# A change to a kernel

A Trainium2 kernel in Tile for eight cores. Each change is traced through the code before it is run; then its result is given, and at the end why.

## The inputs

From the reference program:

~~~python
D_MODEL = 1024
BATCH = 1
SEQ = 1024
DEPTH = 1
HEAD_DIM = 64
ATTN_HEADS = 8
ATTN_KV_HEADS = 2
ATTN_GROUP = ATTN_HEADS // ATTN_KV_HEADS
RET_HEADS = 8
ATTN_WIDTH = ATTN_HEADS * HEAD_DIM
KV_WIDTH = ATTN_KV_HEADS * HEAD_DIM
RET_WIDTH = RET_HEADS * HEAD_DIM
MIX_WIDTH = ATTN_WIDTH + RET_WIDTH
IN_PROJ = ATTN_WIDTH + 2 * KV_WIDTH + 4 * RET_WIDTH
WINDOW = 128
BLOCK = 128
RET_CHUNK = 128
ROPE_THETA = 10000.0
D_FF = -(-8 * D_MODEL // (3 * 256)) * 256
EPS = 1e-6
NEG_INF = -1e30
kernel_name = "hymba_swa_retention_encoder_block"
_drawn_inputs = setup_float32
def setup_float32(seed: int = 0) -> dict:
    key = jax.random.key(0)
    ks = jax.random.split(key, 16)
    f32 = jnp.float32
    nrm = lambda k, shape, fan_in: jax.random.normal(k, shape, f32) * fan_in ** -0.5
    base_decay = np.log(1.0 - 2.0 ** (-5.0 - np.arange(RET_HEADS))).astype(np.float32)
    base_decay = jnp.asarray(base_decay)[None, :]
    return {
        "x": jax.random.normal(ks[0], (BATCH, SEQ, D_MODEL), f32),
        "attn_norm_w": 1.0 + 0.02 * jax.random.normal(ks[1], (DEPTH, D_MODEL), f32),
        "w_in": nrm(ks[2], (DEPTH, D_MODEL, IN_PROJ), D_MODEL),
        "q_norm_w": 1.0 + 0.02 * jax.random.normal(ks[3], (DEPTH, HEAD_DIM), f32),
        "k_norm_w": 1.0 + 0.02 * jax.random.normal(ks[4], (DEPTH, HEAD_DIM), f32),
        "attn_sink": 0.5 * jax.random.normal(ks[5], (DEPTH, ATTN_HEADS), f32),
        "ret_log_decay_fwd": base_decay * (1.0 + 0.05 * jax.random.normal(ks[6], (DEPTH, RET_HEADS), f32)),
        "ret_log_decay_bwd": base_decay * (1.0 + 0.05 * jax.random.normal(ks[7], (DEPTH, RET_HEADS), f32)),
        "ret_norm_w": 1.0 + 0.02 * jax.random.normal(ks[8], (DEPTH, RET_WIDTH), f32),
        "w_out": nrm(ks[9], (DEPTH, MIX_WIDTH, D_MODEL), MIX_WIDTH),
        "ffn_norm_w": 1.0 + 0.02 * jax.random.normal(ks[10], (DEPTH, D_MODEL), f32),
        "w_gate": nrm(ks[11], (DEPTH, D_MODEL, D_FF), D_MODEL),
        "w_up": nrm(ks[12], (DEPTH, D_MODEL, D_FF), D_MODEL),
        "w_down": nrm(ks[13], (DEPTH, D_FF, D_MODEL), D_FF),
    }
def setup_float32(seed=0):
    import zlib
    import numpy as np
    out = dict(_drawn_inputs(seed))
    spreads = {}
    factors = {'attn_norm_w': 2.84,
     'q_norm_w': 8.0,
     'k_norm_w': 8.0,
     'attn_sink': 8.0,
     'ret_norm_w': 6.842,
     'ffn_norm_w': 4.222}
    for name, (base, spread) in spreads.items():
        noise = np.random.default_rng([zlib.crc32(name.encode()), seed]).standard_normal(out[name].shape)
        drawn = base * np.exp(spread * noise) if base else spread * noise
        out[name] = __import__('jax').numpy.asarray(drawn.astype(out[name].dtype))
    for name, factor in factors.items():
        out[name] = (out[name] * factor).astype(out[name].dtype)
    return out
def setup_inputs():
    return {k: jnp.asarray(v).astype(jnp.bfloat16) for k, v in setup_float32(0).items()}
~~~

## The kernel

This version passes the check below. Parts that the changes do not touch are left out, as marked.

~~~python
from contextlib import ExitStack
import numpy as np
import ml_dtypes
from concourse import bass, mybir
from concourse.libnrt import PhysicalAddress, get_dma_mask_from_physical, logical_to_physical_core_id
BF = mybir.dt.bfloat16
F32 = mybir.dt.float32
ALL = [list(range(8))]
ACTF = mybir.ActivationFunctionType
OP = mybir.AluOpType
AX = mybir.AxisListType
EPS = 1e-6
# ... lines 13 to 20 left out
C_E1D, C_E2D, C_EX = 0, 128, 256
C_T = 384
C_ROPE = 420
C_MASK = C_ROPE + 512
C_N = C_MASK + 768
def _tables():
# ... lines 27 to 30 left out
    for c in range(8):
# ... lines 32 to 63 left out
        halo = [2 * q - 1, 2 * q + 2]
# ... lines 65 to 80 left out
def _peers(arm):
    base = arm.logical - arm.logical % 8
    return arm.logical % 8, [logical_to_physical_core_id(base + r, arm.node_id_4, trn_type="TRN2") for r in range(8)]
def _mask(ph, src, dst):
    return 0xFFFF if src == dst else get_dma_mask_from_physical(ph[src], ph[dst])
def _send(cc, ph, rank, to, src, dst, sem):
    pa = PhysicalAddress.from_phys(ph[to])
    cc.remote_dma_fused([bass.RemoteDMATransfer(
        dma_engine_mask=_mask(ph, rank, to), srcs=[src],
        dsts=[bass.Dst(dst, rid=pa.rid, pnc=pa.pnc, write_sem=sem.sem)])])
def swap_with_sibling(tc, cc, r, dst, src):
    for arm in tc.SwitchCoreId([mybir.EngineType.Pool], n=256):
# ... lines 93 to 107 stand in the diff
    btab = nc.inline_tensor(bt_np, name="btab")
    ftab = nc.inline_tensor(ft_np.reshape(8, 128, 256), name="ftab")
    itab = nc.inline_tensor(np.eye(128).astype(ml_dtypes.bfloat16), name="itab")
    x, out = ins["x"], outs[0]
    def after(a, b):
        tc.add_manual_dep(a.ins, b.ins.name, mybir.DependencyInfo(
            mybir.DependencyClass.Sync, mybir.DependencyReason.DATA), reason="load pacing")
    with tc.sbuf_pool(name="sb", bufs=1) as sb, tc.sbuf_pool(name="wk", bufs=2) as wk, \
            tc.psum_pool(name="ps", bufs=1) as ps, ExitStack() as stack:
        def mm(nm="mm"):
            return ps.tile([128, 512], F32, name="mm", tag="mm", bufs=6)
        def tp():
            return ps.tile([128, 1024], BF, name="tp", tag="tp", bufs=2)
        nrow = sb.tile([16, 128], BF, name="nrow")
        idn_t = sb.tile([128, 128], BF, name="idn")
# ... lines 123 to 127 left out
        ff = sb.tile([128, 2, 2, 64], F32, name="ff")
        dec = sb.tile([128, 3, 4], BF, name="dec")
        tb = sb.tile([128, C_N], BF, name="tb")
        wkv = sb.tile([128, 8, 512], BF, name="wkv", tag="wkv")
        qkw = sb.tile([128, 2, 64], BF, name="qkw")
        wq = sb.tile([128, 8, 512], BF, name="wq", tag="wq")
        wrg = sb.tile([128, 8, 256], BF, name="wrg", tag="wrg")
        rnw = sb.tile([128, 4, 64], BF, name="rnw")
        idn = idn_t[:]
        def ld(out, in_):
            nc.sync.dma_start(out=out, in_=in_)
        ld(xx[:, 0, :], x[0, 0:128, :])
        ld(idn_t[:], itab[:, :])
        ld(xx[:, 1, :], x[0, 128:256, :])
        ld(nrow[0:8, :], ins["attn_norm_w"][0].rearrange("(k p) -> k p", p=128))
        pid = nc.partition_id()
        par = pid % 2
        oth = 1 - par
        nc.scalar.dma_start(out=wak[:, :, 0:64], in_=w_in[:, :, bass.ds(512 + par * 64, 64)])
# ... lines 147 to 162 stand in the diff
        ld(wrg[:], w_in[:, :, bass.ds(2304 + par * 256, 256)])
        ld(tb[:, C_MASK:C_N], tsrc[:, C_MASK:C_N])
        ld(dec[:, 2, :], ins["attn_sink"][0:1, bass.ds(par * 4, 4)].to_broadcast([128, 4]))
        ld(rnw[:].rearrange("p a b -> p (a b)"), ins["ret_norm_w"][0:1, bass.ds(par * 256, 256)].to_broadcast([128, 256]))
        ld(nrow[8:16, :], ins["ffn_norm_w"][0].rearrange("(k p) -> k p", p=128))
        xsel = [xx[:, 0, :], xx[:, 1, :]]
        w_out = ins["w_out"][0]
        wo = [sb.tile([128, 4, 1024], BF, name=f"wo{i}", tag=f"wo{i}") for i in range(2)]
# ... lines 171 to 178 left out
        def load_wo(dep):
            for i, pr in enumerate((par, oth)):
                for hf in range(2):
                    pace(nc.sync.dma_start(out=wo[i][:, 2 * hf:2 * hf + 2, :],
                                           in_=w_out[bass.ds(512 * hf + pr * 256, 256), :].rearrange("(c p) f -> p c f", p=128)), dep)
        GU = [(0, 3), (3, 6), (6, 9), (9, 11)]
        def load_gu(i, dep):
            a, b = GU[i]
            for k in (0, 4):
                for w, nm in ((wg, "w_gate"), (wu, "w_up")):
                    pace(nc.sync.dma_start(out=w[:, k:k + 4, a * 128:b * 128],
                                           in_=ins[nm][0].rearrange("(k p) c -> p k c", p=128)[:, k:k + 4, a * 128:b * 128]), dep)
        def load_wd(dep):
            wd = [None] * 11
            j = 0
            for tag, n in (("wkv", 4), ("wak", 1), ("wq", 4), ("wrg", 2)):
                w = sb.tile([128, n, 1024], BF, name="wd" + tag, tag=tag)
                for a in range(0, n, 2):
                    b = min(n, a + 2)
                    pace(nc.sync.dma_start(out=w[:, a:b, :], in_=ins["w_down"][0, (j + a) * 128:(j + b) * 128, :].rearrange("(k p) c -> p k c", p=128)), dep)
                for i in range(n):
                    wd[j + i] = w[:, i, :]
                j += n
            return wd
        mhalf = sb.tile([128, 16], F32, name="mhalf")
# ... lines 204 to 217 stand in the diff
        wr = sb.tile([128, 2, 2, 2, 64], F32, name="wr")
        def rope_table(eng, i):
            for t in range(2):
                eng.tensor_tensor(out=wr[:, t, i, 0, :], in0=ff[:, t, 0, :], in1=qkw[:, i, :], op=OP.mult)
                eng.tensor_tensor(out=wr[:, t, i, 1, :].rearrange("p (a b) -> p a b", a=2),
                                  in0=ff[:, t, 1, :].rearrange("p (a b) -> p a b", a=2),
                                  in1=qkw[:, i, :].rearrange("p (a b) -> p a b", a=2)[:, ::-1, :], op=OP.mult)
# ... lines 225 to 233 left out
        xT = []
        ss = sb.tile([128, 2], F32, name="ss")
        ms = sb.tile([128, 2], F32, name="ms")
        def bank():
            return ps.tile([128, 1024], BF, name="mmb", tag="mm", bufs=6)
        def x_square(t):
            sq = wk.tile([128, 1024], BF, name="sq", bufs=1)
            nc.scalar.activation(sq[:], xsel[t], ACTF.Square, accum_out=ss[:, t:t + 1])
        x_square(0)
        for t in range(2):
            pa, pb = tp(), bank()
            for k in range(8):
                dst = pa[:, k * 128:(k + 1) * 128] if k < 5 else pb[:, (k - 5) * 128:(k - 4) * 128]
                nc.tensor.transpose(dst, xsel[t][:, k * 128:(k + 1) * 128], idn)
            xo = sb.tile([128, 8, 128], BF, name=f"xT{t}")
            nc.vector.tensor_tensor(out=xo[:, 0:5, :], in0=pa[:, 0:640].rearrange("p (k n) -> p k n", k=5),
                                    in1=nw[:, 0:5].unsqueeze(2).to_broadcast([128, 5, 128]), op=OP.mult)
            for k in (5, 6, 7):
                nc.scalar.activation(xo[:, k, :], pb[:, (k - 5) * 128:(k - 4) * 128], ACTF.Copy, scale=nw[:, k:k + 1])
# ... lines 253 to 271 stand in the diff
        def ea_ops(h):
            nc.scalar.activation(ea[:, h, :], tb[:, C_E1D:C_E1D + 128], ACTF.Copy, scale=L[:, 0, h:h + 1])
            nc.vector.scalar_tensor_tensor(out=ea[:, h, :], in0=tb[:, C_E2D:C_E2D + 128], scalar=L[:, 1, h:h + 1], in1=ea[:, h, :], op0=OP.mult, op1=OP.add)
        def proj(t, w, n):
            p_ = mm()
            for k in range(8):
                nc.tensor.matmul(p_[:, 0:n], lhsT=xT[t][:, k, :], rhs=w[:, k, 0:n], start=k == 0, stop=k == 7)
            return p_
        v4 = lambda a: a.rearrange("p h (a b) -> p h a b", a=2)
        def rope(src, cos, sin, H, dt, nm):
            t1 = wk.tile([128, H, 64], dt, name=nm + "a")
            t2 = wk.tile([128, H, 64], dt, name=nm + "b")
            nc.vector.tensor_tensor(out=t1[:], in0=src, in1=cos.unsqueeze(1).to_broadcast([128, H, 64]), op=OP.mult)
            nc.vector.tensor_tensor(out=v4(t2[:]), in0=v4(src)[:, :, ::-1, :],
                                    in1=sin.rearrange("p (a b) -> p a b", a=2).unsqueeze(1).to_broadcast([128, H, 2, 32]), op=OP.mult)
            return t1, t2
        rope_table(nc.vector, 1)
        pak = [proj(t, wak, 128) for t in range(2)]
# ... lines 290 to 295 left out
        r2 = sb.tile([128, 2], F32, name="r2")
        rsqrt(r2[:], ms[:], 2)
        ep2 = sb.tile([128, 2], F32, name="ep2")
        nc.vector.tensor_scalar_mul(ep2[:], ms[:], EPS)
        rx = [r2[:, t:t + 1] for t in range(2)]
        epsx = [ep2[:, t:t + 1] for t in range(2)]
        kss = sb.tile([128, 2], F32, name="kss")
        kms = sb.tile([128, 2], F32, name="kms")
        ks = []
        for t in range(2):
# ... lines 306 to 331 stand in the diff
            c = C_ROPE + t * 256 + 128
            t1, t2 = rope(krv[:, 0], tb[:, c:c + 64], tb[:, c + 64:c + 128], 4, BF, "rk")
            k2 = sb.tile([128, 4, 64], BF, name=f"rk{t}")
            nc.vector.tensor_tensor(out=k2[:], in0=t1[:], in1=t2[:], op=OP.add)
# ... lines 336 to 409 stand in the diff
            th = wk.tile([128, 256], BF, name="rgt")
            nc.scalar.activation(th[:], prg[t][:, 0:256], ACTF.Tanh, scale=hr2[:, t:t + 1])
            nc.scalar.activation(z[:], prg[t][:, 0:256], ACTF.Copy, scale=hr2[:, t:t + 1])
            pend.append((z, th))
        def gate_pool(t):
            z, th = pend[t]
            zw = wk.tile([128, 256], BF, name="rgw")
            nc.gpsimd.tensor_tensor(out=zw[:], in0=z[:], in1=rnw[:].rearrange("p a b -> p (a b)"), op=OP.mult)
            s_ = sb.tile([128, 4, 64], BF, name=f"sg{t}")
            s2_ = s_[:].rearrange("p a b -> p (a b)")
# ... lines 420 to 445 stand in the diff
            qxi[t] = qx
        rows = lambda h: slice((h % 2) * 64, (h % 2) * 64 + 64)
        def ret_scores(t):
            s2 = [mm(), mm()]
            for h in range(4):
                nc.tensor.matmul(s2[h % 2][:, (h // 2) * 128:(h // 2) * 128 + 128], lhsT=rkT[t][rows(h), h // 2, :], rhs=rqT[t][rows(h), h, :], start=True, stop=True)
            sd = sb.tile([128, 4, 128], BF, name=f"sd{t}")
            for a in range(2):
# ... lines 454 to 482 stand in the diff
            msk, mraw = st
            cm = C_MASK + t * 384
            for h in hs:
                mk = wk.tile([128, 384], F32, name="mk", tag="mk", bufs=6)
                nc.vector.tensor_tensor_reduce(out=mk[:], in0=s4[h][:, 0:384], in1=tb[:, cm:cm + 384], scale=sc[t][:, h:h + 1], scalar=NEG,
                                               op0=OP.add, op1=OP.max, accum_out=mraw[:, h:h + 1])
                msk.append(mk)
            return st
        def attn_shift(t, mraw):
            nm_ = sb.tile([128, 4], F32, name=f"nm{t}")
            nc.vector.scalar_tensor_tensor(out=nm_[:], in0=mraw[:], scalar=-1.0, in1=nsink[:], op0=OP.mult, op1=OP.min)
# ... lines 494 to 527 stand in the diff
            den = sb.tile([128, 4], F32, name=f"den{t}")
            nc.vector.tensor_tensor(out=den[:], in0=ov[:, :, 64], in1=es[:], op=OP.add)
            rd = sb.tile([128, 4], F32, name=f"rd{t}")
            nc.vector.reciprocal(rd[:], den[:])
            nc.vector.tensor_tensor(out=y[:, 0:4, :], in0=ov[:, :, 0:64], in1=rd[:].unsqueeze(2).to_broadcast([128, 4, 64]), op=OP.mult)
# ... lines 533 to 538 left out
        def ret_sq(t, o_):
            sq = wk.tile([128, 4, 64], F32, name="osq", tag="f256", bufs=4)
            nc.scalar.activation(sq[:], h4(o_[:, 0:256]), ACTF.Square)
            return sq
        def ret_norm2(items):
# ... lines 544 to 549 left out
            def rest():
              res = {}
              for t, o_, sq in items:
                og = wk.tile([128, 4, 64], F32, name="og", tag="f256", bufs=4)
                nc.vector.tensor_tensor(out=og[:], in0=h4(o_[:, 0:256]), in1=sg[t][:], op=OP.mult)
                res[t] = (og, rr[:, t])
              return res
            return rest
        def ret_out(t, st, y):
            og, rr = st
            nc.vector.tensor_tensor(out=y[:, 4:8, :], in0=og[:], in1=rr.unsqueeze(2).to_broadcast([128, 4, 64]), op=OP.mult)
        ys = [sb.tile([128, 8, 64], BF, name=f"y{t}") for t in range(2)]
        yTs = [sb.tile([128, 4, 128], BF, name=f"yT{t}") for t in range(2)]
        def y_tr(t, part, eng):
            pt = tp()
# ... lines 565 to 567 left out
            dst = yTs[t][:, 2 * part:2 * part + 2, :]
# ... lines 569 to 577 left out
        def ret_norm(t, o_, sq):
            oss = sb.tile([128, 4], F32, name=f"oss{t}")
            rr = sb.tile([128, 4], F32, name=f"rr{t}")
            nc.vector.tensor_reduce(out=oss[:], in_=sq[:], axis=AX.X, op=OP.add)
            nc.vector.tensor_scalar(out=oss[:], in0=oss[:], scalar1=1.0 / 64, scalar2=EPS, op0=OP.mult, op1=OP.add)
            rsqrt(rr[:], oss[:], 4)
            return rr
        def ret_gate(t, o_):
# ... lines 586 to 601 stand in the diff
                sq = wk.tile([128, 1024], BF, name="sq", bufs=1)
                nc.scalar.activation(sq[:, a:b], hb[:, t, a:b], ACTF.Square, accum_out=hs[:, t, i:i + 1])
            nc.vector.tensor_reduce(out=hm[:, t:t + 1], in_=hs[:, t], axis=AX.X, op=OP.add)
            nc.vector.tensor_scalar(out=hm[:, t:t + 1], in0=hm[:, t:t + 1], scalar1=1.0 / 1024, scalar2=EPS, op0=OP.mult, op1=OP.add)
            rsqrt(hr[:, t:t + 1], hm[:, t:t + 1], 1)
# ... lines 607 to 621 left out
        def ffn_mm(t, js):
            p_ = mm()
            for i, j in enumerate(js):
                for g, w in enumerate((wg, wu)):
                    for k in range(8):
                        last = nc.tensor.matmul(p_[:, (2 * g + i) * 128:(2 * g + i) * 128 + 128], lhsT=w[:, k, j * 128:(j + 1) * 128],
                                                rhs=mT[:, t, k, :], start=k == 0, stop=k == 7)
            return p_, js, last
        def ffn_act(t, st):
            p_, js, _ = st
            n = len(js) * 128
            th = wk.tile([128, 256], F32, name="th")
            nc.scalar.activation(th[:, 0:n], p_[:, 0:n], ACTF.Tanh, scale=0.5)
            ga = wk.tile([128, 256], F32, name="ga")
            nc.vector.scalar_tensor_tensor(out=ga[:, 0:n], in0=th[:, 0:n], scalar=1.0, in1=p_[:, 0:n], op0=OP.add, op1=OP.mult)
            nc.vector.scalar_tensor_tensor(out=actT[:, js[0]:js[0] + len(js), t, :], in0=ga[:, 0:n].rearrange("p (j n) -> p j n", n=128), scalar=0.5,
# ... lines 638 to 723 stand in the diff
        def down(i, t):
            a, b = PIECES[i]
            p_ = mm()
            for j in range(11):
                nc.tensor.matmul(p_[:, 0:b - a], lhsT=actT[:, j, bass.ds(t, 1), :].rearrange("p o n -> p (o n)"), rhs=wd[j][:, a:b], start=j == 0, stop=j == 10)
            return p_
        def sib_part(i):
# ... lines 731 to 733 left out
            swap_with_sibling(tc, cc, cc.sems[i], drs[i][:], dss[i][:])
        def own_part(i):
# ... lines 736 to 742 left out
            gather_to_first(tc, cc, cc.sems[4 + i], gats[i], fin[:])
# ... lines 744 to 753 left out
~~~

## The check

Each version is built for the chip and then run in the instruction-level simulator with its race detector on. The run must end, and the outputs must be finite and agree with the reference within bounds. A version can fail by a data race, a semaphore race, a deadlock, NaN or inf, wrong values, a read of memory that it has not written, or a refusal by the build. The simulator fills memory that was never written with NaN and refuses most reads of bytes that still belong to an earlier tile. Tile gives a tile its slot at its first write; tiles of one tag take their slots in the order in which the code first writes them, while other ready work may be reordered; a deadlock over slots is found when the kernel is built.

## Change 1, to the kernel above

~~~diff
--- before.py
+++ after.py
@@ -93,15 +93,20 @@
         rank, ph = _peers(arm)
         _send(cc, ph, rank, rank ^ 1, src, dst, r)
     cc.wait_inc(r, 16, acquire=[dst])
+def _count(ph, dst, srcs):
+    return sum(bin(_mask(ph, k, dst)).count("1") for k in srcs)
+def exchange(tc, cc, r, dst, moves):
+    for arm in tc.SwitchCoreId([mybir.EngineType.Pool], n=256):
+        rank, ph = _peers(arm)
+        for d, o, i in moves:
+            _send(cc, ph, rank, (rank + d) % 8, i, o, r)
+        cc.wait_inc(r, _count(ph, rank, [(rank - d) % 8 for d, _, _ in moves]), acquire=dst)
 def gather_to_first(tc, cc, r, dst, src):
     for arm in tc.SwitchCoreId([mybir.EngineType.Pool], n=256):
         rank, ph = _peers(arm)
         _send(cc, ph, rank, 0, src, dst[:, rank, :], r)
         if rank == 0:
-            cc.wait_inc(r, sum(bin(_mask(ph, k, 0)).count("1") for k in range(8)), acquire=[dst])
-def all_gather(cc, r, dst, src):
-    cc.remote_dma_broadcast_einops(dst, src, remote_sem=r, repeat="R p f -> S p R f")
-    cc.wait_inc(r, 16, acquire=[dst])
+            cc.wait_inc(r, _count(ph, 0, range(8)), acquire=[dst])
 def kernel(tc, ins, outs):
     nc = tc.nc
     bt_np, ft_np = _tables()
@@ -147,16 +152,15 @@
         nc.scalar.dma_start(out=wak[:, :, 64:128], in_=w_in[:, :, bass.ds(640 + par * 64, 64)])
         nc.scalar.preload_act_table_set("exp_and_others")
         tsrc = btab[bass.ds(pid, 1)].rearrange("o p c -> p (o c)")
-        for i, k in enumerate((0, 4)):
+        for k in (0, 4):
             ld(wkv[:, k:k + 4, 0:256], w_in[:, k:k + 4, bass.ds(1280 + par * 256, 256)])
             ld(wkv[:, k:k + 4, 256:512], w_in[:, k:k + 4, bass.ds(1792 + par * 256, 256)])
-            if i == 0:
-                ld(ff[:].rearrange("p a b c -> p (a b c)"), ftab[bass.ds(pid, 1)].rearrange("o p c -> p (o c)"))
-                ld(qkw[:, 0, :], ins["q_norm_w"][0:1, :].to_broadcast([128, 64]))
-                ld(qkw[:, 1, :], ins["k_norm_w"][0:1, :].to_broadcast([128, 64]))
-                ld(dec[:, 0, :], ins["ret_log_decay_fwd"][0:1, bass.ds(par * 4, 4)].to_broadcast([128, 4]))
-                ld(dec[:, 1, :], ins["ret_log_decay_bwd"][0:1, bass.ds(par * 4, 4)].to_broadcast([128, 4]))
-                ld(tb[:, 0:C_MASK], tsrc[:, 0:C_MASK])
+        ld(ff[:].rearrange("p a b c -> p (a b c)"), ftab[bass.ds(pid, 1)].rearrange("o p c -> p (o c)"))
+        ld(qkw[:, 1, :], ins["k_norm_w"][0:1, :].to_broadcast([128, 64]))
+        ld(dec[:, 0, :], ins["ret_log_decay_fwd"][0:1, bass.ds(par * 4, 4)].to_broadcast([128, 4]))
+        ld(dec[:, 1, :], ins["ret_log_decay_bwd"][0:1, bass.ds(par * 4, 4)].to_broadcast([128, 4]))
+        ld(tb[:, 0:C_MASK], tsrc[:, 0:C_MASK])
+        ld(qkw[:, 0, :], ins["q_norm_w"][0:1, :].to_broadcast([128, 64]))
         for k in (0, 4):
             ld(wq[:, k:k + 4, 0:256], w_in[:, k:k + 4, bass.ds(par * 256, 256)])
             ld(wq[:, k:k + 4, 256:512], w_in[:, k:k + 4, bass.ds(768 + par * 256, 256)])
@@ -204,14 +208,14 @@
         nc.vector.memset(mhalf[:], -0.5)
         def rsqrt(dst, src, n):
             nc.gpsimd.tensor_tensor(out=dst, in0=src, in1=mhalf[:, 0:n], op=OP.pow)
-        ex = sb.tile([128, 388], BF, name="ex")
+        ex = sb.tile([128, 2, 194], BF, name="ex")
         exf = sb.tile([128, 256], BF, name="exf")
-        agk = sb.tile([128, 8, 388], BF, name="agk", tag="agk")
-        agf = sb.tile([128, 8, 256], BF, name="agf")
-        nc.gpsimd.memset(ex[:, 256:388], 1.0)
+        halo = [sb.tile([128, 194], BF, name=f"halo{t}") for t in range(2)]
+        rinp = sb.tile([128, 3, 256], BF, name="rinp")
+        nc.gpsimd.memset(ex[:, :, 192:194], 1.0)
         yTr = [sb.tile([128, 4, 128], BF, name=f"yTr{t}") for t in range(2)]
         mT = sb.tile([128, 2, 8, 128], BF, name="mT")
-        cc = stack.enter_context(tc.collective(replica_groups=ALL, sems=4, shared_outs=[agk[:], agf[:], yTr[0][:], yTr[1][:]]))
+        cc = stack.enter_context(tc.collective(replica_groups=ALL, sems=4, shared_outs=[halo[0][:], halo[1][:], rinp[:], yTr[0][:], yTr[1][:]]))
         stack.enter_context(tc.manual_schedule(engines={mybir.EngineType.PE, mybir.EngineType.DVE, mybir.EngineType.Activation, mybir.EngineType.Pool}))
         bc = lambda i: g9[:, i, :].unsqueeze(2).to_broadcast([128, 4, 64])
         h4 = lambda a: a.rearrange("p (h d) -> p h d", h=4)
@@ -253,19 +257,12 @@
             xT.append(xo)
         x_square(1)
         L = sb.tile([128, 2, 4], F32, name="L")
-        nc.vector.scalar_tensor_tensor(out=L[:], in0=dec[:, 0:2, :], scalar=-1.0, in1=dec[:, 0:2, :], op0=OP.mult, op1=OP.min)
         nsink = sb.tile([128, 4], F32, name="nsink")
         e9 = sb.tile([128, 9, 4], F32, name="e9")
         e9b = sb.tile([128, 9, 4], F32, name="e9b")
-        T = lambda i: tb[:, C_T + 9 * i:C_T + 9 * i + 9].unsqueeze(2).to_broadcast([128, 9, 4])
         g9 = sb.tile([128, 9, 4], F32, name="g9")
         lr = sb.tile([128, 2, 4], F32, name="lr")
-        nc.vector.tensor_tensor(out=e9[:], in0=T(0), in1=L[:, 0, :].unsqueeze(1).to_broadcast([128, 9, 4]), op=OP.mult)
-        nc.vector.tensor_tensor(out=e9b[:], in0=T(1), in1=L[:, 1, :].unsqueeze(1).to_broadcast([128, 9, 4]), op=OP.mult)
-        nc.vector.tensor_tensor(out=lr[:], in0=L[:], in1=tb[:, C_T + 27:C_T + 29].unsqueeze(2).to_broadcast([128, 2, 4]), op=OP.mult)
-        nc.vector.tensor_tensor(out=e9[:], in0=e9[:], in1=e9b[:], op=OP.add)
-        nc.vector.tensor_tensor(out=lr[:, 0, :], in0=lr[:, 0, :], in1=lr[:, 1, :], op=OP.add)
-        nc.vector.tensor_tensor(out=e9[:], in0=e9[:], in1=T(2), op=OP.add)
+        T = lambda i: tb[:, C_T + 9 * i:C_T + 9 * i + 9].unsqueeze(2).to_broadcast([128, 9, 4])
         DT = sb.tile([128, 4, 128], F32, name="DT")
         XI = sb.tile([128, 4, 128], BF, name="XI")
         ea = sb.tile([128, 4, 128], F32, name="ea")
@@ -306,26 +303,34 @@
             sq = wk.tile([128, 64], F32, name="ksq")
             nc.scalar.activation(sq[:], pak[t][:, 0:64], ACTF.Square, accum_out=kss[:, t:t + 1])
         for t in range(2):
-            nc.scalar.activation(ex[:, 256 + 66 * t:320 + 66 * t], pak[t][:, 64:128], ACTF.Copy, scale=rx[t])
+            t1, t2 = rope(pak[t][:, 0:64].unsqueeze(1), wr[:, t, 1, 0, :], wr[:, t, 1, 1, :], 1, F32, "ak")
+            k_ = wk.tile([128, 64], F32, name="ks")
+            nc.vector.tensor_tensor(out=k_[:], in0=t1[:, 0, :], in1=t2[:, 0, :], op=OP.add)
+            ks.append(k_)
         for t in range(2):
             nc.vector.tensor_scalar(out=kms[:, t:t + 1], in0=kss[:, t:t + 1], scalar1=1.0 / 64, scalar2=epsx[t], op0=OP.mult, op1=OP.add)
         fk = sb.tile([128, 2], F32, name="fk")
         rsqrt(fk[:], kms[:], 2)
         for t in range(2):
-            t1, t2 = rope(pak[t][:, 0:64].unsqueeze(1), wr[:, t, 1, 0, :], wr[:, t, 1, 1, :], 1, F32, "ak")
-            k_ = wk.tile([128, 64], F32, name="ks")
-            nc.vector.tensor_tensor(out=k_[:], in0=t1[:, 0, :], in1=t2[:, 0, :], op=OP.add)
-            ks.append(k_)
-        nc.scalar.activation(g9[:], e9[:], ACTF.Exp)
-        for h in range(4):
-            ea_ops(h)
+            nc.scalar.activation(ex[:, t, 128:192], pak[t][:, 64:128], ACTF.Copy, scale=rx[t])
+        nc.vector.scalar_tensor_tensor(out=L[:], in0=dec[:, 0:2, :], scalar=-1.0, in1=dec[:, 0:2, :], op0=OP.mult, op1=OP.min)
+        nc.vector.tensor_tensor(out=e9[:], in0=T(0), in1=L[:, 0, :].unsqueeze(1).to_broadcast([128, 9, 4]), op=OP.mult)
+        nc.vector.tensor_tensor(out=e9b[:], in0=T(1), in1=L[:, 1, :].unsqueeze(1).to_broadcast([128, 9, 4]), op=OP.mult)
+        nc.vector.tensor_tensor(out=lr[:], in0=L[:], in1=tb[:, C_T + 27:C_T + 29].unsqueeze(2).to_broadcast([128, 2, 4]), op=OP.mult)
+        nc.vector.tensor_tensor(out=e9[:], in0=e9[:], in1=e9b[:], op=OP.add)
+        nc.vector.tensor_tensor(out=lr[:, 0, :], in0=lr[:, 0, :], in1=lr[:, 1, :], op=OP.add)
+        nc.vector.tensor_tensor(out=e9[:], in0=e9[:], in1=T(2), op=OP.add)
         kds = []
         for t in range(2):
             kd = wk.tile([128, 2, 64], BF, name="kd")
             nc.vector.tensor_scalar(out=kd[:], in0=ks[t][:].unsqueeze(1).to_broadcast([128, 2, 64]), scalar1=fk[:, t:t + 1], scalar2=None, op0=OP.mult)
             kds.append(kd)
+        nc.scalar.activation(g9[:], e9[:], ACTF.Exp)
+        rope_table(nc.gpsimd, 0)
         rk, rv, kzs = [], [], []
-        pq = []
+        kps = tp()
+        for t in range(2):
+            nc.tensor.transpose(kps[:, t * 128:(t + 1) * 128], kds[t][:].rearrange("p a d -> p (a d)"), idn)
         def ret_keys(t):
             krv = sb.tile([128, 2, 4, 64], BF, name=f"krv{t}")
             nc.scalar.activation(krv[:], pkv[t][:].rearrange("p (a h d) -> p a h d", a=2, h=4), ACTF.Copy, scale=rx[t])
@@ -336,74 +341,91 @@
             kz = sb.tile([128, 4, 2, 64], BF, name=f"kz{t}")
             for a, eng in ((1, nc.gpsimd), (0, nc.vector)):
                 eng.tensor_tensor(out=kz[:, :, a, :], in0=k2[:], in1=g9[:, a, :].unsqueeze(2).to_broadcast([128, 4, 64]), op=OP.mult)
-            for h in (2 * t, 2 * t + 1):
-                nc.scalar.activation(XI[:, h, :], tb[:, C_EX:C_EX + 128], ACTF.Exp, scale=lr[:, 0, h:h + 1])
             rk.append(k2); rv.append(krv[:, 1]); kzs.append(kz)
+        def xi_ops(h):
+            nc.scalar.activation(XI[:, h, :], tb[:, C_EX:C_EX + 128], ACTF.Exp, scale=lr[:, 0, h:h + 1])
+        nc.vector.tensor_copy(ex[:, :, 0:128], kps[:, 0:256].rearrange("p (t n) -> p t n", t=2))
+        exchange(tc, cc, cc.sems[0], [halo[0][:], halo[1][:]], [(2, halo[0][:], ex[:, 1, :]), (6, halo[1][:], ex[:, 0, :])])
         ret_keys(0)
-        pq.append(proj(0, wq, 512))
-        kps = tp()
+        ret_keys(1)
+        ep64 = sb.tile([128, 2], F32, name="ep64")
+        nc.vector.tensor_scalar_mul(ep64[:], ep2[:], 64.0)
+        hr2 = sb.tile([128, 2], F32, name="hr2")
+        nc.vector.tensor_scalar_mul(hr2[:], r2[:], 0.5)
+        for h in range(4):
+            ea_ops(h)
+        pq = [proj(0, wq, 512), mm()]
+        aqT, rqT, rkT, qxi, sc, sg = [], [], [], [None, None], [None, None], []
+        qss = sb.tile([128, 2, 4], F32, name="qss")
+        qms = sb.tile([128, 2, 4], F32, name="qms")
+        prg, qas, qds = [], [], []
+        def pq1(ks_):
+            for k in ks_:
+                nc.tensor.matmul(pq[1][:], lhsT=xT[1][:, k, :], rhs=wq[:, k, :], start=k == 0, stop=k == 7)
+        def q_square(t, src):
+            for h in range(4):
+                sq = wk.tile([128, 64], F32, name="qsq")
+                nc.scalar.activation(sq[:], src[:, h], ACTF.Square, accum_out=qss[:, t, h:h + 1])
+        def q_scale(t):
+            nc.vector.tensor_scalar(out=qms[:, t], in0=qss[:, t], scalar1=1.0, scalar2=ep64[:, t:t + 1], op0=OP.mult, op1=OP.add)
+            fq = sb.tile([128, 4], F32, name=f"fq{t}")
+            rsqrt(fq[:], qms[:, t], 4)
+            sc[t] = fq
+        def q_rope(t, src):
+            t1, t2 = rope(src, wr[:, t, 0, 0, :], wr[:, t, 0, 1, :], 4, F32, "aq")
+            qa = wk.tile([128, 4, 64], BF, name="qa")
+            nc.vector.tensor_tensor(out=qa[:], in0=t1[:], in1=t2[:], op=OP.add)
+            qas.append(qa)
+        def rq_rope(t, qr):
+            c = C_ROPE + t * 256
+            t1, t2 = rope(qr, tb[:, c:c + 64], tb[:, c + 64:c + 128], 4, BF, "rq")
+            qd = wk.tile([128, 4, 2, 64], BF, name="qd")
+            nc.vector.tensor_tensor(out=qd[:], in0=t1[:].unsqueeze(2).to_broadcast([128, 4, 2, 64]),
+                                    in1=t2[:].unsqueeze(2).to_broadcast([128, 4, 2, 64]), op=OP.add)
+            qds.append(qd)
+        big = [sb.tile([128, 8, 128], BF, name=f"qkT{t}") for t in range(2)]
+        def aq_transposes(t):
+            pt = tp()
+            for j in range(2):
+                nc.tensor.transpose(pt[:, j * 128:(j + 1) * 128], qas[t][:, 2 * j:2 * j + 2, :].rearrange("p a d -> p (a d)"), idn)
+            nc.scalar.activation(big[t][:, 0:2, :], pt[:, 0:256].rearrange("p (k n) -> p k n", k=2), ACTF.Copy)
+            aqT.append(big[t][:, 0:2, :])
+        def r_transposes(t):
+            pt = tp()
+            for j in range(2):
+                nc.tensor.transpose(pt[:, j * 128:128 + j * 128], rk[t][:, 2 * j:2 * j + 2, :].rearrange("p a d -> p (a d)"), idn)
+            for h in range(4):
+                nc.tensor.transpose(pt[:, 256 + h * 128:384 + h * 128], qds[t][:, h, :, :].rearrange("p a d -> p (a d)"), idn)
+            nc.scalar.activation(big[t][:, 2:8, :], pt[:, 0:768].rearrange("p (k n) -> p k n", k=6), ACTF.Copy)
+            rkT.append(big[t][:, 2:4, :]); rqT.append(big[t][:, 4:8, :])
+        kvp = ps.tile([128, 2, 4, 64], F32, name="kvp", tag="mm", bufs=6)
+        pq1(range(4))
         for t in range(2):
-            nc.tensor.transpose(kps[:, t * 128:(t + 1) * 128], kds[t][:].rearrange("p a d -> p (a d)"), idn)
-        nc.vector.tensor_copy(ex[:, 0:256], kps[:, 0:256])
-        rope_table(nc.gpsimd, 0)
-        all_gather(cc, cc.sems[0], agk[:], ex[:])
-        ret_keys(1)
-        pq.append(proj(1, wq, 512))
-        kvp = ps.tile([128, 2, 4, 64], F32, name="kvp", tag="mm", bufs=6)
-        def kv_state(t):
             for h in range(4):
                 nc.tensor.matmul(kvp[:, t, h, :], lhsT=kzs[t][:, h, :, :].rearrange("p a d -> p (a d)"), rhs=rv[t][:, h, :], start=True, stop=True)
-        kv_state(0)
-        kv_state(1)
+        av0 = h4(pq[0][:, 0:256])
+        q_rope(0, av0)
+        q_square(0, av0)
+        qr0 = wk.tile([128, 4, 64], BF, name="qr")
+        nc.scalar.activation(qr0[:], h4(pq[0][:, 256:512]), ACTF.Copy, scale=rx[0])
+        q_scale(0)
         f1 = sb.tile([128, 4, 64], F32, name="f1")
         f2 = sb.tile([128, 4, 64], F32, name="f2")
         kv = sb.tile([128, 2, 4, 64], F32, name="kv")
         nc.vector.tensor_tensor(out=f1[:], in0=kvp[:, 0], in1=bc(3), op=OP.mult)
         nc.vector.tensor_tensor(out=f2[:], in0=kvp[:, 1], in1=bc(4), op=OP.mult)
-        nc.vector.tensor_tensor(out=h4(exf[:]), in0=f1[:], in1=f2[:], op=OP.add)
-        all_gather(cc, cc.sems[3], agf[:], exf[:])
-        prg = []
-        halo = [None, None]
-        slots = [(pid + 6) % 8, (pid + 2) % 8]
-        for t in range(2):
-            o = 1 - t
-            hk = sb.tile([128, 194], BF, name=f"halo{t}")
-            hc = nc.gpsimd.tensor_copy(hk[:, 0:128], agk[:, bass.ds(slots[t], 1), o * 128:(o + 1) * 128].rearrange("p o c -> p (o c)"))
-            nc.gpsimd.tensor_copy(hk[:, 128:194], agk[:, bass.ds(slots[t], 1), 256 + o * 66:322 + o * 66].rearrange("p o c -> p (o c)"))
-            halo[t] = hk
-        load_wo(hc)
-        load_gu(0, hc)
-        ep64 = sb.tile([128, 2], F32, name="ep64")
-        nc.vector.tensor_scalar_mul(ep64[:], ep2[:], 64.0)
-        hr2 = sb.tile([128, 2], F32, name="hr2")
-        nc.vector.tensor_scalar_mul(hr2[:], r2[:], 0.5)
-        aqT, rqT, rkT, qxi, sc, sg = [], [], [], [None, None], [], []
-        qss = sb.tile([128, 2, 4], F32, name="qss")
-        qms = sb.tile([128, 2, 4], F32, name="qms")
-        st = []
-        for t in range(2):
-            av = h4(pq[t][:, 0:256])
-            qr = wk.tile([128, 4, 64], BF, name="qr")
-            for h in range(4):
-                sq = wk.tile([128, 64], F32, name="qsq")
-                nc.scalar.activation(sq[:], av[:, h], ACTF.Square, accum_out=qss[:, t, h:h + 1])
-            nc.scalar.activation(qr[:], h4(pq[t][:, 256:512]), ACTF.Copy, scale=rx[t])
-            if t == 0:
-                nc.scalar.activation(DT[:], ea[:], ACTF.Exp)
-                nc.scalar.activation(kv[:], kvp[:], ACTF.Copy)
-            t1, t2 = rope(av, wr[:, t, 0, 0, :], wr[:, t, 0, 1, :], 4, F32, "aq")
-            qa = wk.tile([128, 4, 64], BF, name="qa")
-            nc.vector.tensor_tensor(out=qa[:], in0=t1[:], in1=t2[:], op=OP.add)
-            nc.vector.tensor_scalar(out=qms[:, t], in0=qss[:, t], scalar1=1.0, scalar2=ep64[:, t:t + 1], op0=OP.mult, op1=OP.add)
-            fq = sb.tile([128, 4], F32, name=f"fq{t}")
-            rsqrt(fq[:], qms[:, t], 4)
-            sc.append(fq)
-            c = C_ROPE + t * 256
-            t1, t2 = rope(qr[:], tb[:, c:c + 64], tb[:, c + 64:c + 128], 4, BF, "rq")
-            qd = wk.tile([128, 4, 2, 64], BF, name="qd")
-            nc.vector.tensor_tensor(out=qd[:], in0=t1[:].unsqueeze(2).to_broadcast([128, 4, 2, 64]),
-                                    in1=t2[:].unsqueeze(2).to_broadcast([128, 4, 2, 64]), op=OP.add)
-            st.append((qa, qd))
+        exfo = nc.vector.tensor_tensor(out=h4(exf[:]), in0=f1[:], in1=f2[:], op=OP.add)
+        exchange(tc, cc, cc.sems[3], [rinp[:]], [(2 * k, rinp[:, 3 - k, :], exf[:]) for k in (1, 2, 3)])
+        load_wo(exfo)
+        aq_transposes(0)
+        pq1(range(4, 8))
+        aq1 = sb.tile([128, 512], F32, name="aq1")
+        rq_rope(0, qr0[:])
+        xi_ops(0)
+        xi_ops(1)
+        nc.scalar.activation(aq1[:], pq[1][:], ACTF.Copy)
+        nc.scalar.activation(kv[:], kvp[:], ACTF.Copy)
+        nc.vector.tensor_scalar_mul(nsink[:], dec[:, 2, :], -1.0)
         pend = []
         def gate(t):
             z = wk.tile([128, 256], BF, name="rgz")
@@ -420,26 +442,6 @@
             nc.gpsimd.tensor_tensor(out=s2_, in0=th[:], in1=zw[:], op=OP.mult)
             nc.gpsimd.tensor_tensor(out=s2_, in0=s2_, in1=zw[:], op=OP.add)
             sg.append(s_)
-        def q_transposes(t):
-            qa, qd = st[t]
-            pt = tp()
-            for j in range(2):
-                nc.tensor.transpose(pt[:, j * 128:(j + 1) * 128], qa[:, 2 * j:2 * j + 2, :].rearrange("p a d -> p (a d)"), idn)
-            big = sb.tile([128, 8, 128], BF, name=f"qkT{t}", tag=f"qkT{t}")
-            nc.scalar.activation(big[:, 0:2, :], pt[:, 0:256].rearrange("p (k n) -> p k n", k=2), ACTF.Copy)
-            for j in range(2):
-                nc.tensor.transpose(pt[:, 256 + j * 128:384 + j * 128], rk[t][:, 2 * j:2 * j + 2, :].rearrange("p a d -> p (a d)"), idn)
-            for h in range(4):
-                nc.tensor.transpose(pt[:, 512 + h * 128:640 + h * 128], qd[:, h, :, :].rearrange("p a d -> p (a d)"), idn)
-            nc.scalar.activation(big[:, 2:8, :], pt[:, 256:1024].rearrange("p (k n) -> p k n", k=6), ACTF.Copy)
-            aqT.append(big[:, 0:2, :]); rkT.append(big[:, 2:4, :]); rqT.append(big[:, 4:8, :])
-        prg.append(proj(0, wrg, 256))
-        q_transposes(0)
-        prg.append(proj(1, wrg, 256))
-        gate(0)
-        gate(1)
-        q_transposes(1)
-        nc.vector.tensor_scalar_mul(nsink[:], dec[:, 2, :], -1.0)
         def mk_qxi(t):
             qx = sb.tile([128, 4, 128], BF, name=f"qxi{t}")
             nc.vector.tensor_tensor(out=qx[:], in0=rqT[t], in1=XI[:], op=OP.mult)
@@ -454,29 +456,26 @@
                 nc.vector.tensor_tensor(out=sd[:].rearrange("p (j a) n -> p a j n", a=2)[:, a], in0=h4(s2[a][:])[:, 0:2],
                                         in1=DT[:].rearrange("p (j a) n -> p a j n", a=2)[:, a], op=OP.mult)
             return sd
-        def qk_local(t):
+        def qk(t):
             s4 = [mm() for h in range(4)]
             for h in range(4):
-                nc.tensor.matmul(s4[h][:, 0:256], lhsT=aqT[t][rows(h), h // 2, :], rhs=ex[rows(h), 0:256], start=True, stop=True)
-            return s4
-        def qk_halo(t, s4):
+                nc.tensor.matmul(s4[h][:, 0:256].rearrange("p (t n) -> p t n", t=2), lhsT=aqT[t][rows(h), h // 2, :], rhs=ex[rows(h), :, 0:128], start=True, stop=True)
             for h in range(4):
                 nc.tensor.matmul(s4[h][:, 256:384], lhsT=aqT[t][rows(h), h // 2, :], rhs=halo[t][rows(h), 0:128], start=True, stop=True)
+            return s4
         rin = sb.tile([128, 4, 64], F32, name="rin")
-        for k in range(1, 4):
-            src = agf[:, bass.ds((pid + 2 * k) % 8, 1), :].rearrange("p o (h d) -> p (o h) d", h=4)
-            if k == 1:
-                nc.gpsimd.tensor_tensor(out=rin[:], in0=src, in1=bc(5), op=OP.mult)
-            else:
-                tmp = wk.tile([128, 4, 64], F32, name="rtmp", tag="f256", bufs=4)
-                nc.gpsimd.tensor_tensor(out=tmp[:], in0=src, in1=bc(4 + k), op=OP.mult)
-                nc.gpsimd.tensor_tensor(out=rin[:], in0=rin[:], in1=tmp[:], op=OP.add)
         grin = sb.tile([128, 4, 64], F32, name="grin")
-        gin = nc.gpsimd.tensor_tensor(out=grin[:], in0=rin[:], in1=bc(2), op=OP.mult)
         St = [sb.tile([128, 4, 64], BF, name=f"St{t}") for t in range(2)]
         A, B = slice(0, 64), slice(64, 128)
-        gate_pool(0)
-        gate_pool(1)
+        def states_in():
+            for k in range(3):
+                for h in range(4):
+                    src = rinp[:, k, h * 64:h * 64 + 64]
+                    if k == 0:
+                        nc.vector.tensor_scalar(out=rin[:, h, :], in0=src, scalar1=g9[:, 5, h:h + 1], scalar2=None, op0=OP.mult)
+                    else:
+                        nc.vector.scalar_tensor_tensor(out=rin[:, h, :], in0=src, scalar=g9[:, 5 + k, h:h + 1], in1=rin[:, h, :], op0=OP.mult, op1=OP.add)
+            nc.gpsimd.tensor_tensor(out=grin[:], in0=rin[:], in1=bc(2), op=OP.mult)
         def attn_max(t, s4, hs, st=None):
             if st is None:
                 st = ([], sb.tile([128, 4], F32, name=f"mraw{t}"))
@@ -494,34 +493,35 @@
             es = sb.tile([128, 4], F32, name=f"es{t}")
             nc.vector.tensor_tensor(out=es[:], in0=nm_[:], in1=nsink[:], op=OP.subtract)
             return nm_, es
-        def attn_exp(t, st, dve):
+        def attn_exp(t, st, between=None):
             msk, nm_, es = st
-            vs = [ex[:, 256:321], ex[:, 322:387], halo[t][:, 128:193]]
+            vs = [ex[:, 0, 128:193], ex[:, 1, 128:193], halo[t][:, 128:193]]
             Pm = []
             for h in range(4):
                 P = wk.tile([128, 384], BF, name="P", tag="P", bufs=4)
                 nc.scalar.activation(P[:], msk[h][:], ACTF.Exp, bias=nm_[:, h:h + 1])
                 Pm.append(P)
+                if h == 1 and between:
+                    between()
             nc.scalar.activation(es[:], es[:], ACTF.Exp)
-            def rest():
-                op_ = mm()
-                Ps, PTs = [], []
-                def e(h):
-                    pt = tp()
-                    for j in range(3):
-                        nc.tensor.transpose(pt[:, j * 128:(j + 1) * 128], Pm[h][:, j * 128:(j + 1) * 128], idn)
-                    PT = wk.tile([128, 384], BF, name="PT", tag="PT", bufs=4)
-                    if dve[h]:
-                        nc.vector.tensor_copy(PT[:], pt[:, 0:384])
-                    else:
-                        nc.scalar.activation(PT[:], pt[:, 0:384], ACTF.Copy)
-                    PTs.append(PT)
-                def v(h):
-                    for j in range(3):
-                        nc.tensor.matmul(op_[:, h * 65:h * 65 + 65], lhsT=PTs[h][:, j * 128:(j + 1) * 128], rhs=vs[j], start=j == 0, stop=j == 2)
-                e(0); e(1); v(0); e(2); v(1); e(3); v(2); v(3)
-                rest.res = (op_, es)
-            return rest
+            PTs = []
+            box = []
+            def e(h, dve):
+                pt = tp()
+                for j in range(3):
+                    nc.tensor.transpose(pt[:, j * 128:(j + 1) * 128], Pm[h][:, j * 128:(j + 1) * 128], idn)
+                PT = wk.tile([128, 384], BF, name="PT", tag="PT", bufs=4)
+                if dve:
+                    nc.vector.tensor_copy(PT[:], pt[:, 0:384])
+                else:
+                    nc.scalar.activation(PT[:], pt[:, 0:384], ACTF.Copy)
+                PTs.append(PT)
+            def v(h):
+                if not box:
+                    box.append(mm())
+                for j in range(3):
+                    nc.tensor.matmul(box[0][:, h * 65:h * 65 + 65], lhsT=PTs[h][:, j * 128:(j + 1) * 128], rhs=vs[j], start=j == 0, stop=j == 2)
+            return e, v, lambda: (box[0], es)
         def attn_out(t, st, y):
             op_, es = st
             ov = op_[:, 0:260].rearrange("p (h d) -> p h d", h=4)
@@ -586,16 +586,19 @@
             og = wk.tile([128, 4, 64], F32, name="og", tag="f256", bufs=4)
             nc.vector.tensor_tensor(out=og[:], in0=h4(o_[:, 0:256]), in1=sg[t][:], op=OP.mult)
             return og
-        def state_in(t):
-            R, O = (A, B) if t == 0 else (B, A)
+        def state_copy(t):
+            R = A if t == 0 else B
             nc.scalar.activation(St[t][R], rin[R], ACTF.Copy)
+        def state_add(t):
+            O = B if t == 0 else A
             nc.vector.tensor_tensor(out=St[t][O], in0=grin[O], in1=kv[O, 1 - t], op=OP.add)
         def out_proj(t, hp, recv):
             for f in range(2):
                 for c in range(4):
                     src, wi = (yTr[t], 1) if recv else (yTs[t], 0)
-                    nc.tensor.matmul(hp[f][:], lhsT=src[:, c, :], rhs=wo[wi][:, c, f * 512:(f + 1) * 512],
-                                     start=not recv and c == 0, stop=recv and c == 3)
+                    m = nc.tensor.matmul(hp[f][:], lhsT=src[:, c, :], rhs=wo[wi][:, c, f * 512:(f + 1) * 512],
+                                         start=not recv and c == 0, stop=recv and c == 3)
+            return m
         def h_sum(t, hp):
             for i, (a, b) in enumerate(((0, 256), (256, 512), (512, 768), (768, 1024))):
                 nc.vector.tensor_tensor(out=hb[:, t, a:b], in0=hp[a // 512][:, a % 512:a % 512 + b - a], in1=xsel[t][:, a:b], op=OP.add)
@@ -638,86 +641,111 @@
                                            in1=p_[:, 256:256 + n].rearrange("p (j n) -> p j n", n=128), op0=OP.mult, op1=OP.mult)
         JS = [(0, 1), (2, 3), (4, 5), (6, 7), (8, 9), (10,)]
         sds = [None, None]
-        s4a = qk_local(0)
-        qk_halo(0, s4a)
-        a0 = attn_max(0, s4a, range(4))
+        s4 = qk(0)
+        a0 = attn_max(0, s4, range(4))
         sh0 = attn_shift(0, a0[1])
+        prg.append(proj(0, wrg, 256))
+        r_transposes(0)
+        prg.append(proj(1, wrg, 256))
+        xi_ops(2)
+        xi_ops(3)
+        nc.scalar.activation(DT[:], ea[:], ACTF.Exp)
+        gate(0)
+        gate_pool(0)
+        states_in()
         sds[0] = ret_scores(0)
         mk_qxi(0)
-        at0 = attn_exp(0, (a0[0],) + sh0, (0, 1, 0, 1))
-        state_in(0)
-        s4b = qk_local(1)
-        qk_halo(1, s4b)
+        state_add(0)
+        e, v, res = attn_exp(0, (a0[0],) + sh0, lambda: state_copy(0))
+        gate(1)
+        e(0, 1)
+        e(1, 1)
         o0 = ret_mm(0)
         sq0 = ret_sq(0, o0)
-        a1 = attn_max(1, s4b, range(2))
+        v(0)
+        q_rope(1, h4(aq1[:, 0:256]))
+        e(2, 1)
+        v(1)
+        e(3, 1)
+        v(2)
         rr0 = ret_norm(0, o0, sq0)
-        at0()
+        v(3)
+        aq_transposes(1)
+        q_square(1, h4(aq1[:, 0:256]))
         og0 = ret_gate(0, o0)
-        attn_out(0, at0.res, ys[0])
+        attn_out(0, res(), ys[0])
         y_tr(0, 0, 1)
         ret_out(0, (og0, rr0), ys[0])
+        s4 = qk(1)
         y_tr(0, 1, 0)
         swap_with_sibling(tc, cc, cc.sems[1], yTr[0][:], yTs[0][:])
+        q_scale(1)
         hp0 = [mm(), mm()]
-        out_proj(0, hp0, False)
-        attn_max(1, s4b, range(2, 4), a1)
+        first = out_proj(0, hp0, False)
+        for i in range(4):
+            load_gu(i, first)
+        wd = load_wd(first)
+        qr1 = wk.tile([128, 4, 64], BF, name="qr")
+        nc.scalar.activation(qr1[:], h4(aq1[:, 256:512]), ACTF.Copy, scale=rx[1])
+        a1 = attn_max(1, s4, range(4))
         sh1 = attn_shift(1, a1[1])
-        at1 = attn_exp(1, (a1[0],) + sh1, (0, 1, 0, 1))
+        rq_rope(1, qr1[:])
+        r_transposes(1)
+        e, v, res = attn_exp(1, (a1[0],) + sh1)
+        out_proj(0, hp0, True)
         sds[1] = ret_scores(1)
         mk_qxi(1)
-        out_proj(0, hp0, True)
-        state_in(1)
+        state_copy(1)
+        state_add(1)
+        gate_pool(1)
         dg0 = h_sum(0, hp0)
         o1 = ret_mm(1)
         sq1 = ret_sq(1, o1)
+        e(0, 1)
+        e(1, 0)
+        v(0)
+        e(2, 1)
+        v(1)
+        e(3, 0)
+        v(2)
+        v(3)
         rr1 = ret_norm(1, o1, sq1)
         nrp = tp()
         nc.tensor.transpose(nrp[:, 0:16], nrow[:], idn[0:16, 0:16])
         nc.vector.tensor_copy(nw[:, 8:16], nrp[:, 8:16])
+        og1 = ret_gate(1, o1)
+        attn_out(1, res(), ys[1])
+        ret_out(1, (og1, rr1), ys[1])
         h_transpose(0, dg0)
-        at1()
-        fa = ffn_mm(0, JS[0])
-        load_gu(1, fa[2])
-        load_gu(2, fa[2])
-        load_gu(3, fa[2])
-        wd = load_wd(fa[2])
-        og1 = ret_gate(1, o1)
-        attn_out(1, at1.res, ys[1])
-        ret_out(1, (og1, rr1), ys[1])
-        ffn_act(0, fa)
         y_tr(1, 0, 1)
         y_tr(1, 1, 0)
         swap_with_sibling(tc, cc, cc.sems[2], yTr[1][:], yTs[1][:])
-        fa = ffn_mm(0, JS[1])
-        ffn_act(0, fa)
+        ffn_act(0, ffn_mm(0, JS[0]))
         hp1 = [mm(), mm()]
         out_proj(1, hp1, False)
+        ffn_act(0, ffn_mm(0, JS[1]))
+        out_proj(1, hp1, True)
         fa = ffn_mm(0, JS[2])
-        ffn_act(0, fa)
-        out_proj(1, hp1, True)
-        fa = ffn_mm(0, JS[3])
         dg1 = h_sum(1, hp1)
         ffn_act(0, fa)
-        fa = ffn_mm(0, JS[4])
-        ffn_act(0, fa)
+        ffn_act(0, ffn_mm(0, JS[3]))
         h_transpose(1, dg1)
-        fa = ffn_mm(0, JS[5])
-        ffn_act(0, fa)
-        for js in JS:
-            fa = ffn_mm(1, js)
-            ffn_act(1, fa)
-        stack.pop_all().close()
         PIECES = [(0, 256), (256, 512), (512, 768), (768, 1024)]
-        gats, drs, dss = [], [], []
-        for i, (a, b) in enumerate(PIECES):
+        gats = []
+        for i in range(4):
             if i % 2 == 0:
                 gp = sb.tile([128, 2, 8, 256], BF, name=f"gat{i}", tag=f"wo{i // 2}")
             gats.append(gp[:, i % 2])
+            nc.gpsimd.memset(gats[i], 0.0)
+        ffn_act(0, ffn_mm(0, JS[4]))
+        ffn_act(0, ffn_mm(0, JS[5]))
+        for js in JS:
+            ffn_act(1, ffn_mm(1, js))
+        stack.pop_all().close()
+        drs, dss = [], []
+        for i, (a, b) in enumerate(PIECES):
             drs.append(sb.tile([128, b - a], BF, name=f"drecv{i}"))
             dss.append(sb.tile([128, b - a], BF, name=f"dsib{i}"))
-        for g in gats:
-            nc.gpsimd.memset(g, 0.0)
         cc = stack.enter_context(tc.collective(replica_groups=ALL, sems=8, shared_outs=gats + [g[:] for g in drs]))
         stack.enter_context(tc.manual_schedule(engines={mybir.EngineType.PE, mybir.EngineType.DVE, mybir.EngineType.Activation, mybir.EngineType.Pool}))
         fo = out[0].rearrange("(r p) f -> p r f", p=128)
~~~

### Trace

1. The diff in order.
   - Helpers: `all_gather` goes; `_count` and `exchange` arrive (remote sends and a counted wait on Pool).
   - Loads: `ff`, `qkw`, `dec` and `tb` move after `wkv`; `qkw[:, 0, :]` is last.
   - Buffers: `ex` becomes [128,2,194]; `halo` and `rinp` replace `agk` and `agf` in `shared_outs`.
   - Decay and key hunks: `L`, `e9`, `lr` and `g9` are computed later; `kps` moves ahead of `ret_keys`; `rope_table(nc.gpsimd, 0)` moves ahead of `kps`.
   - Query hunk: `pq[1]` is built in two halves; `aq1` copies it; `kvp`, `exf` and the second exchange follow; `big` loses its explicit tag.
   - Score and state hunks: `qk`, `states_in`, `state_copy`, `state_add`; `attn_exp` returns `e`, `v` and a getter.
   - Schedule: `mm` (6 slots) and `tp` (2 slots) tiles in a new order; weight loads are paced by `exfo` and `first`; the `gats` memsets move before the first collective closes.

2. Do the halos come from the right cores? The move `(2, halo[0][:], ex[:, 1, :])` makes rank r send its block 1 to r+2, so rank 3 receives from 1 and rank 0 from 6. The old `slots[0] = (pid + 6) % 8` with `o = 1` picks the same. The move with 6 brings block 0 from r+2, as `slots[1]` did. The middle case rank 4 gets 2 and 6; the last, rank 7, gets 5 and 1. Same data.

3. Do the states pair with the right factors? Move k writes `rinp[:, 3 - k, :]` at r+2k, so the sender is r-2k = r+2(4-k). Slot 2 (k=1) holds r+6, slot 1 r+4, slot 0 r+2. The old loop multiplied r+2 by row 5, r+4 by 6 and r+6 by 7. `states_in` uses `g9[:, 5, ...]` for slot 0 and `5 + k` after: 5, 6, 7. All 3*256 columns are written remotely before the reads, in four 64-column heads. The operands are SBUF with [128,1] scalars on VectorE, which is legal.

4. Can a semaphore wait pass early? `exchange` waits for the sum of the mask bits of every sender. For rank 0 on `sems[0]` the senders are 6 and 2; on `sems[3]` they are 6, 4 and 2. Each engine in a mask gives one increment, and the Trainium skill says that only the full count shows a landed DMA. The sum equals all increments that this semaphore receives, so no subset meets it. `gather_to_first` used this sum for several senders too. `sems[1]` and `sems[2]` keep the swaps, so no semaphore serves two phases of the first collective. The `acquire` lists name both halo tiles and the whole `rinp`.

5. Are the sent bytes complete? `ex[:, :, 192:194]` is set to one, `ex[:, t, 128:192]` comes from ScalarE, and `ex[:, :, 0:128]` from `kps`. That makes 128+64+2 = 194 columns of each block, all before the exchange in code. `vs` reads 65 columns, 128 to 192, ending in a one; the halo has the same layout. `exf` is fully written by the `exfo` instruction, and neither source is rewritten, so sends in flight cannot see changed bytes.

6. Can Pool deadlock on the exchange? Its earlier work includes `rsqrt(fk)` and the rope table. `ex` needs `kds`, hence `fk`, `ks` and `wr[:, t, 1]` from VectorE. None needs the halo, so every core sends before it waits. Then Pool and VectorE make `kz`, PE makes `kvp`, VectorE makes `exf`, and Pool sends again. `q_scale(0)` asks Pool for `rsqrt` before that, and its `qss` comes from ScalarE reading `pq[0]`. The chain has no return edge.

7. Does the split group in `pq[1]` keep its partial sum? `pq1(range(4))` has start at k=0; `kvp` matmuls with start follow, then k=4..7 with stop at 7. The Trainium skill says a starting matmul clears bits over its own 2 KiB bank. `pq[1]` fills a 2 KiB tile, `kvp` is 2*4*64*4 = 2048 bytes in another slot, and the transposes use `tp`. No clear reaches the open group.

8. Are the six `mm` slots enough? Before the queries the tiles include two banks, two `pak`, two `pkv`. `pq[0]`, `pq[1]`, `kvp` take slots whose readers precede. `qk(0)` takes four; `pkv`, `pq[0]`, `pq[1]`, `kvp` have readers already emitted, down to the `kv` copy. `prg` takes the next two, and `ret_scores(0)` takes two after `attn_max(0)`. `o0` and `box[0]` follow; their readers `ret_gate` and `attn_out` stand before `qk(1)`. Next `qk(1)` plus `hp0` is exactly 4+2 = 6, and `prg[1]` was freed by `gate(1)`. `ret_scores(1)` comes after `attn_max(1)`. Then two scores, two `hp0`, `o1` and the new output make six at most. In the FFN each tile's reader follows within two tiles. No wait targets a reader that is queued behind it.

9. And the two `tp` slots? `e(0,1)`, `e(1,1)` have VectorE copies before `q_rope(1)`, which needs `aq1` and the rope table. `aq_transposes(1)` comes after `v(3)`, with `qas[1]` ready. For t=1, `e(1,0)` copies on ScalarE after `ret_sq(1)` and the `h_sum` squares; those need `ret_mm(1)` and `h_sum(0)`, which precede the transposes on PE and VectorE. Each evacuation can run.

10. Are the list entries in order? `qas`, `qds`, `aqT`, `rkT`, `rqT` append 0 then 1; `sg` appends in `gate_pool(0)`, then `(1)`, before `ret_gate(1)`. `XI` heads 0..3 and `DT` precede `mk_qxi(0)` and `ret_scores(0)`; `nsink` precedes `attn_shift(0)`. `big` columns 0:2, 2:4 and 4:8 match the transpose order. `sc[1]` is set before `attn_max(1)`.

11. Are `aq1` values right? It is an unscaled float32 copy of `pq[1]`; the old code used unscaled PSUM for rope and squares, with `rx` only on the retention half, as `qr1` does now.

12. Weight reuse: `load_wd(first)` rewrites the tags `wkv`, `wak`, `wq`, `wrg`; their readers, the last being `proj(1, wrg, 256)`, are emitted before `first`. The `gats` memsets reuse `wo0` and `wo1`, 2*8*256*2 = 8192 bytes each, after `out_proj(1, hp1, True)`, the last reader. They still precede the second collective. The tiles behind lines 171 to 178 are not printed.

13. Space: `agf` frees 4096 bytes, `rinp` adds 1536 and `aq1` 2048; `halo` and `ex` keep their sizes and `agk` only leaves. No growth.

14. The riskiest new access is the read of `rinp` after three remote senders share `sems[3]`; the full-sum wait with `acquire=dst` closes it. The slot peak of exactly six at `hp0` also closes. No fault follows from the printed lines, so the forecast is a pass; left-out lines that might use a removed name are the remaining doubt.

Verdict before the run: it passes the check (chance of passing: 84 in 100).

### Result

The version passed the check.

## Why change 1 passed

A near version read memory that it had not written, or went out of bounds:

~~~text
concourse.bass_interp.WorkerFailure: Worker process crashed during simulation: 2 (exit code 1), 6 (exit code 1), 8 (exit code 1)
Worker 2 raised RuntimeError: Attempt to read data for sbuf tensor XI_228 (id: 47) accessed memory that's partially uninitialized
(The other workers' errors are in this exception's `raised`, and on stderr.)
~~~

From that version to this one:

~~~diff
--- before.py
+++ after.py
@@ -648,4 +648,6 @@
         r_transposes(0)
         prg.append(proj(1, wrg, 256))
+        xi_ops(2)
+        xi_ops(3)
         nc.scalar.activation(DT[:], ea[:], ACTF.Exp)
         gate(0)
@@ -689,6 +691,4 @@
         sh1 = attn_shift(1, a1[1])
         rq_rope(1, qr1[:])
-        xi_ops(2)
-        xi_ops(3)
         r_transposes(1)
         e, v, res = attn_exp(1, (a1[0],) + sh1)
~~~

The place most easily broken is `XI`, whose per-head writes moved out of `ret_keys` into separate `xi_ops(h)` calls. `mk_qxi(t)` reads all of it: `in1=XI[:]`, four heads of 128 columns. In this version `xi_ops(0)` and `xi_ops(1)` stand after `rq_rope(0, qr0[:])`, and `xi_ops(2)`, `xi_ops(3)` stand before `gate(0)`, so all four precede `mk_qxi(0)` in the code.

The near version differs only in those two calls: they stood after `rq_rope(1, qr1[:])`, far behind `mk_qxi(0)`. Heads 2 and 3 were then unwritten at the first read, and its message names `XI_228` as "partially uninitialized". The deciding rule comes from the code and that message: a dependency that Tile itself adds for a read runs only to a write already issued in the code, so Tile adds no wait for a later write.

The exchanges hold by their counts. Here `cc.wait_inc` only declares the gain and holds no engine; later reads of the tiles in `acquire=dst` wait for the sum over all senders. `qk(t)` reads `halo[t]` and `states_in()` reads `rinp` after those declarations, and each exchange has its own semaphore.

On a chip. No chip run of this version is shown, and a pass in the simulator leaves that open.

The trace in hindsight. Step 10 decided it: "`XI` heads 0..3 and `DT` precede `mk_qxi(0)`", the very order the near version broke. Step 14 nevertheless named `rinp` as riskiest.

Step 1, "a counted wait on Pool", and step 4, "`exchange` waits for the sum", are false: `cc.wait_inc` executes nothing here and holds no engine, so Pool does not stall on that count at the exchange; the later readers of the acquired tiles wait. In step 6, "every core sends before it waits" holds of those readers, not of a wait on Pool. Step 1 also lists `kvp`, `exf` and the second exchange after the copy into `aq1`; in the code they stand between the two halves of `pq[1]`, before that copy. Step 8, "`prg[1]` was freed by `gate(1)`", is right, but "In the FFN each tile's reader follows within two tiles" fails for `hp1[0]`: three later tiles, `hp1[1]` and those of JS[1] and JS[2], come before `h_sum(1, hp1)` reads it. Slots still suffice, as the run shows. Step 12 left open the unprinted tiles of lines 171 to 178; the pass settles that doubt and the left-out users of removed names for the simulator.

To carry over. When a change scatters one tile's per-head writes over a hand-ordered schedule, check that every part is issued in the code before the first read of the whole tile.
